# A change to a kernel

A Trainium2 kernel in raw Bass. Each change is traced through the code before it is run; then its result is given, and at the end why.

## The inputs

From the reference program:

~~~python
D_MODEL = 1024
BATCH = 1
SEQ = 128
DEPTH = 1
DEC_BATCH = 1
DEC_SEQ = 512
PAST_LEN = 128
GRID_W = 64
N_FOUR_GROUPS = 4
FOUR_GROUP = 128
FOUR_W = N_FOUR_GROUPS * FOUR_GROUP
N_HEADS = 4
HEAD_K = 128
HEAD_V = 128
HGRN_K_W = N_HEADS * HEAD_K
HGRN_V_W = N_HEADS * HEAD_V
D_FF = 2816
CHUNK = 32
N_MOD = 9
EPS = 1e-6
IN_COLS = FOUR_W + 3 * HGRN_K_W + 2 * HGRN_V_W + 2 * D_MODEL
kernel_name = "hybrid_fnet_hgrn2_macaron_diffusion_step"
_drawn_inputs = setup_inputs
def setup_inputs(seed: int = 0) -> dict:
    key = jax.random.key(seed)
    ks = jax.random.split(key, 17)
    n = jax.random.normal
    f32 = jnp.float32
    return {
        "x_prompt": n(ks[0], (BATCH, SEQ, D_MODEL), f32),
        "x_sample": n(ks[1], (DEC_BATCH, DEC_SEQ, D_MODEL), f32),
        "state_hgrn": 0.5 * n(ks[2], (DEC_BATCH, DEPTH, 2, N_HEADS, HEAD_K, HEAD_V), f32),
        "c": n(ks[3], (DEC_BATCH, D_MODEL), f32),
        "c_ctx": n(ks[4], (D_MODEL,), f32),
        "w_mod": 0.5 * D_MODEL ** -0.5 * n(ks[5], (DEPTH, D_MODEL, N_MOD * D_MODEL), f32),
        "b_mod": 0.01 * n(ks[6], (DEPTH, N_MOD * D_MODEL), f32),
        "norm_pre": 1.0 + 0.05 * n(ks[7], (DEPTH, 3, D_MODEL), f32),
        "norm_post": 1.0 + 0.05 * n(ks[8], (DEPTH, 3, D_MODEL), f32),
        "ffn_w_in": D_MODEL ** -0.5 * n(ks[9], (DEPTH, 2, D_MODEL, 2 * D_FF), f32),
        "ffn_w_out": D_FF ** -0.5 * n(ks[10], (DEPTH, 2, D_FF, D_MODEL), f32),
        "w_in": D_MODEL ** -0.5 * n(ks[11], (DEPTH, D_MODEL, IN_COLS), f32),
        "w_four": FOUR_W ** -0.5 * n(ks[12], (DEPTH, FOUR_W, D_MODEL), f32),
        "hgrn_gain": 1.0 + 0.05 * n(ks[13], (DEPTH, HGRN_V_W), f32),
        "w_hgrn": HGRN_V_W ** -0.5 * n(ks[14], (DEPTH, HGRN_V_W, D_MODEL), f32),
        "w_out": D_MODEL ** -0.5 * n(ks[15], (DEPTH, D_MODEL, D_MODEL), f32),
        "lb_logits": 0.5 * n(ks[16], (DEPTH + 1, 2, HGRN_K_W), f32),
    }
def setup_inputs(seed=0):
    import zlib
    import numpy as np
    out = dict(_drawn_inputs(seed))
    spreads = {}
    factors = {'state_hgrn': 8.0, 'norm_post': 3.451, 'hgrn_gain': 6.248}
    for name, (base, spread) in spreads.items():
        noise = np.random.default_rng([zlib.crc32(name.encode()), seed]).standard_normal(out[name].shape)
        drawn = base * np.exp(spread * noise) if base else spread * noise
        out[name] = __import__('jax').numpy.asarray(drawn.astype(out[name].dtype))
    for name, factor in factors.items():
        out[name] = (out[name] * factor).astype(out[name].dtype)
    return out
~~~

## The kernel

This version passes the check below. Parts that the changes do not touch are left out, as marked.

~~~python
import concourse.bass as bass
from concourse import mybir
P = 128
D = 1024
KT = D // P
CTX, LAT = 128, 512
T = CTX + LAT
HALF = T // 2
QT = T // 4
NCH = T // P
DFF = 2816
FT = DFF // P
NH = 4
NMOD = 9
EPS = 1e-6
TB = T * 4
W_IN_GATES = 3072
fp32 = mybir.dt.float32
fp32r = mybir.dt.float32r
u8 = mybir.dt.uint8
ACT = mybir.ActivationFunctionType
ALU = mybir.AluOpType
PHASES = [
    ("ffn0_in", FT, [1, 1]),
    ("ffn0_out", KT // 2, [1] * 6),
    ("mix_heads", NH // 2, [1] * 10),
    ("mix_u", NH // 2, [1, 1]),
    ("mix_merge", KT // 2, [1, 1, 2, 1, 1, 2]),
    ("mix_out", KT // 2, [1, 1]),
    ("ffn1_in", FT, [1, 1]),
    ("ffn1_out", KT // 2, [1] * 6),
]
MOD_EARLY = 4
MOD_LATE = NMOD * D // 512 - MOD_EARLY
MOD_AFTER = (3, 5, 6, 7)
MOD_LATE_FREE = MOD_LATE
HEAD_COLS = [512, 1024, 1536, 2048, 2560]
KEYS = [(0, 0), (0, 1), (0, 2), (0, 3), (1, 0), (1, 2), (1, 3), (1, 4)]
OUT_SPLIT = [(0, 8), (8, 7), (15, 7)]
class Phase:
    def __init__(self, slabs, dmas, bodies, kinds):
        self.base, self.raw0, self.bodies, self.kinds = slabs, list(dmas), bodies, kinds
        self.per = len(kinds)
        self.raw_per = [16 * sum(k for n, k in enumerate(kinds) if n % 2 == s) for s in (0, 1)]
    def slab(self, body, pos):
        return body * self.per + (self.base + pos)
    def raw_need(self, body, pos):
        body, pos = body + pos // self.per, pos % self.per
        s = pos % 2
        within = 16 * sum(k for n, k in enumerate(self.kinds[:pos + 1]) if n % 2 == s)
        return body * self.raw_per[s] + (self.raw0[s] + within)
def plan():
    out, slabs, dmas = {}, 0, [0, 0]
    for name, bodies, kinds in PHASES:
        ph = Phase(slabs, dmas, bodies, kinds)
        out[name] = ph
        slabs += bodies * ph.per
        dmas = [dmas[s] + bodies * ph.raw_per[s] for s in (0, 1)]
    return out, slabs
def hybrid_step_kernel(nc, x_prompt, x_sample, state_hgrn, c, c_ctx, w_mod, b_mod, norm_pre, norm_post,
                       ffn_w_in, ffn_w_out, w_in, w_four, hgrn_gain, w_hgrn, w_out, lb_logits,
                       t_const, t_dft, t_mask, y_prompt, y_sample, new_state):
    PLAN, NSLAB = plan()
    top = [(nc.sbuf_base + 31) // 32 * 32]
    def place(name, shape, dtype, at=None):
        size = mybir.dt.size(dtype)
        for n in shape[1:]:
            size *= n
        if at is None:
            at = top[0]
            top[0] = (at + size + 31) // 32 * 32
        return nc.alloc_sbuf_tensor_at(name, shape, dtype, offset=at)
    XT = place("XT", [P, KT, T], fp32)
# ... lines 74 to 76 left out
    Y = place("Y", [P, KT, T], fp32, at=h_at)
    mid_at = top[0]
    Mhi = place("Mhi", [P, FT, T], fp32r)
    Mlo = place("Mlo", [P, FT, T], fp32r)
    raw = [place(f"raw{s}", [P, KT, P], fp32) for s in (0, 1)]
    Whi = [place(f"Whi{s}", [P, KT, P], fp32r) for s in (0, 1)]
    Wlo = [place(f"Wlo{s}", [P, KT, P], fp32r) for s in (0, 1)]
    TT = [place(f"TT{s}", [P, T], fp32) for s in (0, 1, 2)]
    ident = place("ident", [P, P + 32], fp32)
    ones_d = place("ones_d", [P, P], fp32)
    SEL = place("SEL", [P, 4, P], fp32)
    RQ = place("RQ", [P, QT], fp32)
    VA = place("VA", [P, 120], fp32)
    VB = place("VB", [P, 36], fp32)
    MV = place("MV", [P, NMOD * KT, 2], fp32)
    Avec = place("Avec", [P, 3, KT, 2], fp32)
    Gvec = place("Gvec", [P, 3, KT, 2], fp32)
    LB = place("LB", [P, 5, 8], fp32)
    mask = place("mask", [P, 7, P], u8)
    assert top[0] <= nc.sbuf_usable_end, (top[0], nc.sbuf_usable_end)
    def tile_at(n):
        return mid_at + n * TB
# ... lines 99 to 103 left out
    modw = [place(f"modw{s}", [P, KT, 512], fp32, at=tile_at(11) + 16384 * s) for s in range(4)]
# ... lines 105 to 107 left out
    SW = [place(f"SW{s}", [P, KT, 32], fp32, at=late_at[1] + 16384 + 1024 * s) for s in (0, 1)]
    S2 = place("S2", [P, KT, 62], fp32, at=late_at[1] + 16384 + 2048)
    BT = [place(f"BT{s}", [P, T], fp32, at=tile_at(n)) for s, n in enumerate((37, 38, 39, 40, 41, 42))]
    BH = BT[3:6]
    OUTB = place("OUTB", [P, NCH, D], fp32, at=tile_at(0))
    Yhi = place("Yhi", [P, NH, T], fp32r, at=tile_at(0))
    Ylo = place("Ylo", [P, NH, T], fp32r, at=tile_at(4))
    UT = [place(f"UT{g}", [P, NCH, P], fp32, at=tile_at(18 + 4 * g)) for g in range(NH)]
    VRI = [place(f"VRI{g}", [P, 2, T], fp32, at=tile_at(n)) for g, n in enumerate((32, 34, 37, 40))]
    DFTS = place("DFTS", [P, 512], fp32, at=tile_at(36))
    DFTL = [[place(f"DFTL{part}{a}", [P, 512], fp32, at=tile_at(16 + 8 * part + 4 * (a // 2) + a % 2))
             for a in range(4)] for part in range(2)]
    QD = place("QD", [P, 2, NH, T], fp32, at=tile_at(8))
    KD = place("KD", [P, 2, NH, T], fp32, at=tile_at(16))
    FD = place("FD", [P, 2, NH, T], fp32, at=tile_at(24))
    VT = place("VT", [P, NCH, 512], fp32, at=tile_at(32))
    GT = place("GT", [P, NH, T], fp32, at=tile_at(36))
    AT = place("AT", [P, T], fp32, at=tile_at(0))
    KX = [place(f"KX{n}", [P, T], fp32, at=tile_at(1 + n)) for n in range(2)]
    OSQ = place("OSQ", [P, T], fp32, at=tile_at(3))
    OT = place("OT", [P, T], fp32, at=tile_at(7))
    maskf = place("maskf", [P, 7, P], fp32, at=tile_at(4))
    KTOK = place("KTOK", [P, 8, P], fp32, at=tile_at(40))
    SV = place("SV", [P, 2, 4, P], fp32, at=tile_at(40) + 4096)
    SO = place("SO", [P, 2, P], fp32, at=tile_at(40) + 8192)
# ... lines 133 to 136 left out
    PP = [nc.alloc_psum_tensor(f"PP{n}", [P, 2, 512], fp32) for n in range(4)]
    def halves(n):
        return PP[n][:, :, 0:HALF]
    def flat(n):
        return PP[n][:, :, :].rearrange("p a b -> p (a b)")
    def two(ap):
        return ap.rearrange("p (a b) -> p a b", a=2)
    sems = {}
    def sem(name):
        if name not in sems:
            sems[name] = nc.alloc_semaphore(name)
        return sems[name]
    raw_full = [sem("raw_full0"), sem("raw_full1")]
    hi_done, lo_done = sem("hi_done"), sem("lo_done")
    slab_done = sem("slab_done")
    TOK = [(0, 0, CTX), (1, CTX, T)]
    def level_ap(tensor, hd, first, tokens, h):
        base = tensor[:, 0, hd, first:first + tokens]
        return bass.AP(base.tensor, base.offset,
                       [[2 * NH * T, P], [2 * h, tokens // (2 * h)], [NH * T + h, 2], [1, h]])
    POOL_TILES = (0, 2, 4, 5)
    def x_new_need(b, n):
        if n in POOL_TILES:
            return sem("x_new_pool"), b * len(POOL_TILES) + POOL_TILES.index(n) + 1
        others = [m for m in range(KT) if m not in POOL_TILES]
        return sem("x_new_dve"), b * len(others) + others.index(n) + 1
    def pair_of(hd, lev):
        return 2 + (hd + lev) % 2
# ... lines 165 to 167 left out
    def _(sp):
# ... lines 169 to 179 left out
        for i in range(4):
            sp.dma_start(modw[i][:, :, :], wm[:, :, i * 512:(i + 1) * 512]).then_inc(sem(f"modw_in{i}"), 16)
        def load(ph, body, pos, parts, first=False):
            if not first:
                sp.wait_ge(lo_done, ph.slab(body, pos) - 1)
            for k0, kn, src in parts:
                sp.dma_start(raw[pos % 2][:, k0:k0 + kn, :], src).then_inc(raw_full[pos % 2], 16)
        def col(ap, start):
            return ap[:, :, bass.ds(start, P)]
        def ffn_in_pair(ph, w, j, first=False):
            load(ph, j, 0, [(0, KT, col(w, j * P))], first)
            load(ph, j, 1, [(0, KT, col(w, j * P + DFF))], first)
        def load_mod(i, s):
            sp.dma_start(modl[s][:, :, :], wm[:, :, bass.ds(i * 512, 512)]).then_inc(sem(f"modl_in{s}"), 16)
        def load_ffn_in(f):
            ph = PLAN[f"ffn{f}_in"]
            w = ffn_w_in[0, f].rearrange("(k p) n -> p k n", p=P)
            if f == 0:
                ffn_in_pair(ph, w, 0, first=True)
                sp.wait_ge(sem("mod_mm"), MOD_EARLY)
                sp.wait_ge(sem("h_ready"), KT)
                load_mod(MOD_EARLY, 0)
                load_mod(MOD_EARLY + 1, 1)
                with sp.Fori(0, MOD_LATE // 2 - 1) as jj:
                    for s in range(2):
                        ffn_in_pair(ph, w, jj * 2 + (1 + s))
                        sp.wait_ge(sem("mod_mm"), jj * 2 + (MOD_EARLY + s + 1))
                        load_mod(jj * 2 + (MOD_EARLY + 2 + s), s)
                with sp.Fori(MOD_LATE - 1, FT) as j:
# ... lines 209 to 212 left out
        def load_ffn_out(f):
            ph = PLAN[f"ffn{f}_out"]
            w = ffn_w_out[0, f].rearrange("(k p) n -> p k n", p=P)
            with sp.Fori(0, ph.bodies) as j:
                for n2 in range(2):
                    for s, (k0, kn) in enumerate(OUT_SPLIT):
                        load(ph, j, 3 * n2 + s, [(0, kn, w[:, k0:k0 + kn, bass.ds(j * 2 * P + n2 * P, P)])])
# ... lines 220 to 222 left out
        ph = PLAN["mix_heads"]
# ... lines 224 to 227 left out
        ph = PLAN["mix_u"]
# ... lines 229 to 231 left out
        ph = PLAN["mix_merge"]
# ... lines 233 to 240 left out
        ph = PLAN["mix_out"]
# ... lines 242 to 255 left out
    def _(pool):
        def split_lo(first, count):
            with pool.Fori(0, count // 2) as j:
                for s in range(2):
                    pool.wait_ge(hi_done, j * 2 + (first + s + 1))
                    nc.gpsimd.tensor_tensor(Wlo[s][:, :, :], raw[s][:, :, :], Whi[s][:, :, :].bitcast(fp32),
                                            ALU.subtract).then_inc(lo_done, 1)
        def boundary(b):
            for n in POOL_TILES:
                pool.wait_ge(sem("y_scaled"), b * KT + n + 1)
                nc.gpsimd.tensor_tensor(XT[:, n, :], XT[:, n, :], BT[n % 6][:, :], ALU.add)\
                    .then_inc(sem("x_new_pool"), 1)
        first = 0
        for b, name in enumerate(("mix_heads", "ffn1_in", None)):
            until = PLAN[name].base + 2 if name else NSLAB
            split_lo(first, until - first)
            boundary(b)
            first = until
    @block.tensor
    def _(pe):
        mm = nc.tensor.matmul
        def slab(ph, body, pos, rhs, outs, k_total=KT, first_slab=True, last_slab=True):
            pe.wait_ge(lo_done, ph.slab(body, pos) + 1)
            s = pos % 2
            count = {}
            last = None
            for k, ((hi, lo), out) in enumerate(zip(rhs, outs)):
                n = outs.count(out)
                seen = count.get(out, 0)
                count[out] = seen + 1
                for a, (w, x) in enumerate(((Whi[s], hi), (Whi[s], lo), (Wlo[s], hi))):
                    for half in range(2):
                        last = mm(PP[out][:, half, 0:HALF], w[:, k, :], x[:, half * HALF:(half + 1) * HALF],
                                  start=first_slab and seen == 0 and a == 0,
                                  stop=last_slab and seen == n - 1 and a == 2)
            last.then_inc(slab_done, 1)
        def first_slabs(ph, tiles, ready, before):
            for s in range(2):
                pe.wait_ge(lo_done, ph.slab(0, s) + 1)
            for k in range(KT):
                pe.wait_ge(sem(ready), before + k + 1)
                hi, lo = tiles[k]
                for s in range(2):
                    for a, (w, x) in enumerate(((Whi[s], hi), (Whi[s], lo), (Wlo[s], hi))):
                        for half in range(2):
                            m = mm(PP[s][:, half, 0:HALF], w[:, k, :], x[:, half * HALF:(half + 1) * HALF],
                                   start=k == 0 and a == 0, stop=k == KT - 1 and a == 2)
                    if k == KT - 1:
                        m.then_inc(slab_done, 1)
        h_tiles = [(Hhi[:, k, :], Hlo[:, k, :]) for k in range(KT)]
        def stat(src, pr, one, first=True, last=True):
            for q in range(4):
                m = mm(PP[pr][32 * q:32 * q + 32, 0, 0:QT], one[:, 0:32], src[:, q * QT:(q + 1) * QT],
                       start=first, stop=last)
            return m
        def spread(pr):
            for q in range(4):
                at = q % 2 * QT
                m = mm(PP[pr][:, q // 2, at:at + QT], SEL[:, q, :], RQ[:, :], start=True, stop=True)
            return m
        def spread_x(b):
            pe.wait_ge(sem("x_rstd"), b + 1)
            spread(2).then_inc(sem("x_spread"), 1)
        def transpose(out, in_):
            k = in_.shape[0]
            return nc.tensor.transpose(out, in_, ident[0:k, 0:k])
# ... lines 322 to 324 left out
        transpose(PP[2][:, 1, 0:36], rowsB[:, :]).then_inc(sem("vec_T"), 1)
        pe.wait_ge(sem("x_in"), 32)
        pe.wait_ge(sem("ones_set"), 2)
        def mod_slab(w, vec, first=False):
            for k in range(KT):
                q = k % 4
                m = mm(PP[3][32 * q:32 * q + 32, 0, :], vec(k), w[:, k, :], start=first and k < 4,
                       stop=k >= 4, skip_group_check=not first)
            m.then_inc(sem("mod_mm"), 1)
        def fold_mod(i, rows):
            pe.wait_ge(sem("modrow"), i + 1)
            for q in range(4):
                at = i * P + q * 32
                m = mm(PP[3][:, 1, at:at + 32], rows[:, q * P:(q + 1) * P], ident[:, P:P + 32],
                       start=True, stop=True)
            m.then_inc(sem("mod_fold"), 1)
        for n in range(KT):
            if n >= 2:
                pe.wait_ge(sem("x_sq"), n - 1)
            for ch in range(NCH):
                m = transpose(flat(n % 2)[:, ch * P:(ch + 1) * P], xtok[:, ch, n * P:(n + 1) * P])
            m.then_inc(sem("x_T"), 1)
            if n >= 1:
                pe.wait_ge(sem("x_sq"), n)
                stat(TT[(n - 1) % 2], 2, ones_d, n == 1, False).then_inc(sem("x_stat"), 1)
            if n in MOD_AFTER:
                i = MOD_AFTER.index(n)
                pe.wait_ge(sem(f"modw_in{i}"), 16)
                pe.wait_ge(sem("silu_c"), 2)
                mod_slab(modw[i], lambda k: S2[:, k, 30 - 2 * i:62 - 2 * i], i == 0)
        pe.wait_ge(sem("x_sq"), KT)
        stat(TT[(KT - 1) % 2], 2, ones_d, False, True).then_inc(sem("x_stat"), 1)
        spread_x(0)
        fold_mod(0, modrow)
        def ffn_in(f):
            ph = PLAN[f"ffn{f}_in"]
            def step(j, mod=None, first=False):
                if mod is not None:
                    jj, s = mod
                    pe.wait_ge(sem(f"modl_in{s}"), jj * 16 + 16)
                    pe.wait_ge(sem("sw_set"), j + 1)
                    mod_slab(modl[s], lambda k: SW[s][:, k, :], first)
                if first:
                    return
                pe.wait_ge(sem("gate_ready"), j + (f * FT + 1))
                slab(ph, j, 0, h_tiles, [0] * KT)
                pe.wait_ge(sem("hid_ready"), j + (f * FT + 1))
                slab(ph, j, 1, h_tiles, [1] * KT)
            first_slabs(ph, h_tiles, "h_ready", 2 * f * KT)
            if f == 0:
                pe.wait_ge(sem("modrow"), 1)
                step(0, (0, 0), first=True)
                step(1, (0, 1))
                with pe.Fori(1, MOD_LATE // 2) as jj:
                    for s in range(2):
                        step(jj * 2 + s, (jj, s))
                step(MOD_LATE)
                fold_mod(1, modrowl)
                with pe.Fori(MOD_LATE + 1, FT) as j:
                    step(j)
            else:
                with pe.Fori(1, FT) as j:
                    step(j)
        def ffn_out(f, y0):
            ph = PLAN[f"ffn{f}_out"]
            with pe.Fori(0, ph.bodies) as j:
                for n2 in range(2):
                    pe.wait_ge(sem("y_sq"), j * 2 + (y0 + n2 + 1))
                    for s, (k0, kn) in enumerate(OUT_SPLIT):
                        pe.wait_ge(sem("mid_lo"), f * FT + k0 + kn + 1)
                        slab(ph, j, 3 * n2 + s, [(Mhi[:, k, :], Mlo[:, k, :]) for k in range(k0, k0 + kn)],
                             [n2] * kn, first_slab=s == 0, last_slab=s == 2)
        def boundary(b, y0, last=False):
            pe.wait_ge(sem("acc_done"), y0 + KT + 2)
            stat(TT[2], 3, ones_d).then_inc(sem("y_stat"), 1)
# ... lines 400 to 416 left out
        boundary(0, 0)
        heads, first = PLAN["mix_heads"], PLAN["mix_heads"].base
        def quarter(i, part):
            s = i % 2
# ... lines 421 to 423 left out
            for k in (2 * part, 2 * part + 1):
                hi, lo = h_tiles[k]
                for a, (w, x) in enumerate(((Whi[s], hi), (Whi[s], lo), (Wlo[s], hi))):
                    for half in range(2):
                        m = mm(PP[s][:, half, 0:HALF], w[:, k, :], x[:, half * HALF:(half + 1) * HALF],
# ... lines 429 to 431 left out
        def token_major(i):
            s = i % 2
            pe.wait_ge(sem("t_ready"), i + 1)
            for ch in range(NCH):
                m = transpose(flat(s)[:, ch * P:(ch + 1) * P], TT[s][:, ch * P:(ch + 1) * P])
            m.then_inc(sem("tok_T"), 1)
        def diagonal(hd):
            pe.wait_ge(sem("ks_ready"), hd + 1)
            if hd:
                pe.wait_ge(sem("o_std"), hd)
            for ch in range(NCH):
                cols = slice(ch * P, (ch + 1) * P)
                m = mm(flat(pair_of(hd, 0))[:, cols], KX[0][:, cols], QD[:, 0, hd, cols], start=True, stop=True)
            m.then_inc(sem("lev_mm"), 1)
        def level(hd, lev):
# ... lines 447 to 455 left out
            for ch in range(NCH):
                m = mm(flat(pair_of(hd, lev))[:, ch * P:(ch + 1) * P], KX[lev % 2][:, ch * P:(ch + 1) * P],
                       level_ap(QD, hd, ch * P, P, 1 << (lev - 1)), start=True, stop=True)
            m.then_inc(sem("lev_mm"), 1)
        def keys_to_tokens(hd):
            pe.wait_ge(sem("upd_done"), 8 * hd + 8)
            pe.wait_ge(sem("at_done"), 7 * hd + 6)
            for e, (d, ch) in enumerate(KEYS):
                m = transpose(flat(pair_of(hd, 0))[:, e * P:(e + 1) * P], KD[:, d, hd, ch * P:(ch + 1) * P])
            m.then_inc(sem("kT"), 1)
        def key_values(hd):
            pe.wait_ge(sem("ktok"), hd + 1)
            pe.wait_ge(sem("t_free"), 5 * hd + 4 + 2)
            pe.wait_ge(sem("at_done"), 7 * hd + 7)
            for e, (d, ch) in enumerate(KEYS):
                m = mm(flat(pair_of(hd, 1))[:, e * P:(e + 1) * P], KTOK[:, e, :], VT[:, ch, hd * P:(hd + 1) * P],
                       start=True, stop=True)
            m.then_inc(sem("kv_mm"), 1)
        def outputs(hd):
            pe.wait_ge(sem("sv_done"), hd + 1)
            for ch in range(NCH):
                out = flat(pair_of(hd, 0))[:, ch * P:(ch + 1) * P]
                m = mm(out, VT[:, ch, hd * P:(hd + 1) * P], AT[:, ch * P:(ch + 1) * P], start=True, stop=ch == 0)
                if ch:
                    mm(out, SV[:, 0, ch - 1, :], QD[:, 1, hd, ch * P:(ch + 1) * P], start=False, stop=False)
                    m = mm(out, SV[:, 1, 4 - ch, :], QD[:, 0, hd, ch * P:(ch + 1) * P], start=False, stop=True)
            m.then_inc(sem("o_mm"), 1)
        def output_stat(hd):
            pe.wait_ge(sem("o_sq"), hd + 1)
            stat(OSQ, pair_of(hd, 1), ones_d).then_inc(sem("o_stat"), 1)
        def output_spread(hd):
            pe.wait_ge(sem("o_rstd"), hd + 1)
            spread(pair_of(hd, 0)).then_inc(sem("o_spread"), 1)
        first_slabs(heads, h_tiles, "h_ready", KT)
        for h in range(NH + 1):
            for t in range(20 if h < NH else 16):
                if h or t >= 8:
                    quarter(5 * h + t // 4, t % 4)
                if h and t % 2 and t <= 11:
                    level(h - 1, (t + 3) // 2)
                if h and t == 12:
                    keys_to_tokens(h - 1)
                if h and t == 13:
# ... lines 499 to 519 left out
        def pos_dft(g):
            if g >= 2:
                pe.wait_ge(sem("v_re"), g - 1)
                pe.wait_ge(sem("v_im"), g - 1)
            pr, bank = 2 * (g % 2), g % 2
            mm(PP[pr][:, 0, 0:P], UT[g][:, 0, :], DFTS[:, 256:384], start=True, stop=True)
            mm(PP[pr][:, 0, P:2 * P], UT[g][:, 0, :], DFTS[:, 384:512], start=True, stop=True)
            for part, out in ((0, PP[pr][:, 1, :]), (1, PP[1][:, bank, :])):
                for a in range(4):
                    m = mm(out, UT[g][:, 1 + a, :], DFTL[part][a][:, :], start=a == 0, stop=a == 3)
            m.then_inc(sem("v_ready"), 1)
        def ch_dft(g):
            pe.wait_ge(sem("v_re"), g + 1)
            pe.wait_ge(sem("v_im"), g + 1)
            if g:
                pe.wait_ge(sem("ylo_done"), g)
            for half in range(2):
                cols = slice(half * HALF, (half + 1) * HALF)
                mm(PP[3][:, half, 0:HALF], DFTS[:, 0:P], VRI[g][:, 0, cols], start=True, stop=False)
                m = mm(PP[3][:, half, 0:HALF], DFTS[:, P:2 * P], VRI[g][:, 1, cols], start=False, stop=True)
            m.then_inc(sem("yf_ready"), 1)
        pos_dft(0)
# ... lines 542 to 548 left out
        ph = PLAN["mix_merge"]
        fh = [(Yhi[:, k, :], Ylo[:, k, :]) for k in range(NH)] + [(Ohi[:, k, :], Olo[:, k, :]) for k in range(NH)]
        with pe.Fori(0, ph.bodies) as j:
            for n2 in range(2):
                pe.wait_ge(sem("ga_ready"), j * 2 + (n2 + 1))
                slab(ph, j, 3 * n2, h_tiles, [0] * KT)
                pe.wait_ge(sem("gb_ready"), j * 2 + (n2 + 1))
                slab(ph, j, 3 * n2 + 1, h_tiles, [1] * KT)
                pe.wait_ge(sem("ylo_done"), NH)
                pe.wait_ge(sem("o_done"), NH)
                pe.wait_ge(sem("branch_b"), j * 2 + (n2 + 1))
                slab(ph, j, 3 * n2 + 2, fh, [2] * NH + [3] * NH)
        ph = PLAN["mix_out"]
        mg = [(MGhi[:, k, :], MGlo[:, k, :]) for k in range(KT)]
        pe.wait_ge(sem("ga_ready"), KT + 1)
        pe.wait_ge(sem("gb_ready"), KT + 1)
        first_slabs(ph, mg, "mg_done", 1)
        with pe.Fori(1, ph.bodies) as j:
            for s in range(2):
                pe.wait_ge(sem("y_sq"), j * 2 + (KT + s + 1))
                slab(ph, j, s, mg, [s] * KT)
        boundary(1, KT)
        ffn_in(1)
        ffn_out(1, 2 * KT)
        boundary(2, 2 * KT, last=True)
    @block.scalar
    def _(act):
        A = nc.scalar.activation
        def rms(pr, features=D):
            return A(RQ[:, :], PP[pr][:, 0, 0:QT], ACT.Sqrt, bias=EPS, scale=float(D // features))
        def split_hi(ph, body, pos):
            act.wait_ge(raw_full[pos % 2], ph.raw_need(body, pos + 2))
            A(Whi[pos % 2][:, :, :], raw[pos % 2][:, :, :], ACT.Copy).then_inc(hi_done, 1)
        def slab_wait(ph, body, pos):
            act.wait_ge(slab_done, ph.slab(body, pos) + 1)
        act.wait_ge(sem("vec_T"), 2)
        act.wait_ge(sem("s2_zero"), 1)
        A(VA[:, :], PP[2][:, 0, 0:120], ACT.Copy).then_inc(sem("vec_evac"), 1)
        A(VB[:, :], PP[2][:, 1, 0:36], ACT.Copy).then_inc(sem("vec_evac"), 1)
        A(TT[2][:, 1:2], PP[2][:, 0, 0:1], ACT.Copy).then_inc(sem("gate_ready"), 1)
        A(TT[2][:, 2:3], PP[2][:, 0, 0:1], ACT.Copy).then_inc(sem("mid_hi"), 1)
        A(TT[2][:, 3:4], PP[2][:, 0, 0:1], ACT.Copy).then_inc(sem("ga_ready"), 1)
        A(TT[2][:, 4:5], PP[2][:, 0, 0:1], ACT.Copy).then_inc(sem("gb_ready"), 1)
        A(TT[2][:, 5:6], PP[2][:, 0, 0:1], ACT.Copy).then_inc(sem("y_sq"), 2)
        A(S2[:, :, 30], PP[2][:, 1, 28:36], ACT.Silu).then_inc(sem("silu_c"), 1)
        A(S2[:, :, 31], PP[2][:, 1, 20:28], ACT.Silu).then_inc(sem("silu_c"), 1)
        act.wait_ge(sem("lb_max"), 1)
        A(LB[:, 1:3, :], LB[:, 1:3, :], ACT.Exp).then_inc(sem("lb_exp"), 1)
# ... lines 597 to 604 left out
        def mod_rows(slabs, rows):
            act.wait_ge(sem("mod_mm"), slabs)
            A(rows[:, :], PP[3][:, 0, :], ACT.Copy).then_inc(sem("modrow"), 1)
        mod_rows(MOD_EARLY, modrow)
        ph = PLAN["ffn0_in"]
        for s in range(2):
            act.wait_ge(raw_full[s], 16)
            A(Whi[s][:, :, :], raw[s][:, :, :], ACT.Copy).then_inc(hi_done, 1)
        def make_h(b):
# ... lines 614 to 618 left out
            def full(n):
                act.wait_ge(sem("h_scaled"), b * KT + n + 1)
                if n >= 3:
                    act.wait_ge(sem("h_ready"), b * KT + n - 2)
                for cond, t0, t1 in TOK:
                    m = A(BH[n % 3][:, t0:t1], BT[n % 3][:, t0:t1], ACT.Identity,
                          bias=MV[:, 3 * b * KT + n, cond:cond + 1], scale=Avec[:, b, n, cond:cond + 1])
                m.then_inc(sem("h_full"), 1)
# ... lines 627 to 640 left out
                else:
                    act.wait_ge(*x_new_need(b, n))
                    if n >= 2:
                        act.wait_ge(sem("x_stat"), (b + 1) * KT + n - 1)
                    A(TT[n % 2][:, :], XT[:, n, :], ACT.Square).then_inc(sem("x_sq"), 1)
        def ffn_in(f):
            ph = PLAN[f"ffn{f}_in"]
            def step(j):
                slab_wait(ph, j, 0)
                act.wait_ge(sem("hid_ready"), j + (f * FT + 1))
                A(two(TT[0][:, :]), halves(0), ACT.Silu).then_inc(sem("gate_ready"), 1)
                split_hi(ph, j, 0)
                slab_wait(ph, j, 1)
                split_hi(ph, j, 1)
                act.wait_ge(sem("hid_ready"), j + (f * FT + 2))
                A(Mhi[:, bass.ds(j, 1), :], TT[1][:, :].rearrange("p (a b) -> p a b", a=1), ACT.Copy)\
                    .then_inc(sem("mid_hi"), 1)
            if f == 0:
                with act.Fori(0, MOD_LATE) as j:
                    step(j)
                mod_rows(MOD_EARLY + MOD_LATE, modrowl)
                with act.Fori(MOD_LATE, FT) as j:
                    step(j)
            else:
                with act.Fori(0, FT) as j:
                    step(j)
        def evac_y(j, n2, y0):
            b = y0 // KT
            act.wait_ge(sem("acc_done"), j * 2 + (y0 + n2 + 1))
            n = j * 2 + n2
            A(two(TT[n2][:, :]), halves(n2), ACT.Square).then_inc(sem("y_square"), 1)
            for cond, half, c0, c1 in ((0, 0, 0, CTX), (1, 0, CTX, HALF), (1, 1, 0, HALF)):
                m = A(Y[:, bass.ds(n, 1), half * HALF + c0:half * HALF + c1], PP[n2][:, half:half + 1, c0:c1],
                      ACT.Copy, scale=Gvec[:, b, bass.ds(n, 1), cond])
            m.then_inc(sem("y_sq"), 1)
        def ffn_out(f, y0, last=False):
            ph = PLAN[f"ffn{f}_out"]
            bodies = ph.bodies - 1 if last else ph.bodies
            act.wait_ge(sem("mod_set"), 2)
            with act.Fori(0, bodies) as j:
                for n2 in range(2):
                    for s in range(3):
                        slab_wait(ph, j, 3 * n2 + s)
                        split_hi(ph, j, 3 * n2 + s)
                    evac_y(j, n2, y0)
            if last:
                for n2 in range(2):
                    for s in range(3):
                        slab_wait(ph, bodies, 3 * n2 + s)
                        if 3 * n2 + s < 4:
                            split_hi(ph, bodies, 3 * n2 + s)
                    evac_y(bodies, n2, y0)
        make_h(0)
# ... lines 694 to 696 left out
        make_h(1)
        act.wait_ge(sem("h_ready"), 2 * KT)
        act.dma_start(maskf[:, :, :], t_mask).then_inc(sem("mask_in"), 16)
        def fourier_re(g):
            act.wait_ge(sem("v_ready"), g + 1)
            pr = 2 * (g % 2)
            A(VRI[g][:, :, 0:P], PP[pr][:, 0, 0:2 * P].rearrange("p (a b) -> p a b", a=2), ACT.Copy)
            A(VRI[g][:, 0, P:T], PP[pr][:, 1, :], ACT.Copy).then_inc(sem("v_re"), 1)
        def fourier_hi(g):
            act.wait_ge(sem("yf_ready"), g + 1)
            A(two(Yhi[:, g, :]), halves(3), ACT.Copy).then_inc(sem("yhi_done"), 1)
        heads = PLAN["mix_heads"]
        def evac_slab(i):
            s = i % 2
            act.wait_ge(slab_done, heads.base + i + 1)
            act.wait_ge(sem("t_free"), i + 1)
            func = ACT.Copy if i >= 5 * NH or i % 5 == 3 else ACT.Sigmoid
            A(two(TT[s][:, :]), halves(s), func).then_inc(sem("t_ready"), 1)
            split_hi(heads, 0, i)
        def level_keys(hd, lev):
            if lev == 1:
                act.wait_ge(sem("ks_ready"), hd + 1)
                if hd:
                    act.wait_ge(sem("lev_mm"), 8 * hd)
            else:
                act.wait_ge(sem("upd_done"), 8 * hd + lev)
                act.wait_ge(sem("lev_mm"), 8 * hd + lev - 1)
            h = 1 << (lev - 1)
            A(KX[lev % 2][:, :].rearrange("p (b e c) -> p b e c", e=2, c=h), level_ap(KD, hd, 0, T, h),
              ACT.Copy).then_inc(sem("kx_ready"), 1)
        def load_states(hd):
            for d in range(2):
                act.dma_start(SV[:, d, 0, :], state_hgrn[0, 0, d, hd]).then_inc(sem("state_in"), 16)
        def token_keys(hd):
            act.wait_ge(sem("kT"), hd + 1)
            for bank in range(2):
                m = A(KTOK[:, 4 * bank:4 * bank + 4, :],
                      PP[pair_of(hd, 0)][:, bank, :].rearrange("p (a b) -> p a b", a=4), ACT.Copy)
            m.then_inc(sem("ktok"), 1)
        def context_states(hd):
            act.wait_ge(sem("kv_mm"), hd + 1)
            if hd:
                act.wait_ge(sem("state_out"), 32 * hd)
            pr = pair_of(hd, 1)
            A(SO[:, :, :], PP[pr][:, :, 0:P], ACT.Copy).then_inc(sem("so_ready"), 1)
            act.wait_ge(sem("so_ready"), hd + 1)
            for d in range(2):
                act.dma_start(new_state[0, 0, d, hd], SO[:, d, :]).then_inc(sem("state_out"), 16)
        def output_square(hd):
            act.wait_ge(sem("o_mm"), hd + 1)
            A(OSQ[:, :], flat(pair_of(hd, 0))[:, 0:T], ACT.Square).then_inc(sem("o_sq"), 1)
            if hd + 1 < NH:
                load_states(hd + 1)
        def output_std(hd):
            act.wait_ge(sem("o_stat"), hd + 1)
            rms(pair_of(hd, 1), P).then_inc(sem("o_std"), 1)
        def output_hi(hd):
            act.wait_ge(sem("o_full"), hd + 1)
            A(Ohi[:, hd, :], OT[:, :], ACT.Copy).then_inc(sem("o_hi"), 1)
# ... lines 756 to 798 left out
        ph = PLAN["mix_merge"]
# ... lines 800 to 813 left out
        ph = PLAN["mix_out"]
# ... lines 815 to 825 left out
    def _(dve):
        V = nc.vector
        chain = [0]
        def link(ins):
            chain[0] += 1
            ins.then_inc(sem("dve_chain"), 1)
            dve.wait_ge(sem("dve_chain"), chain[0])
        V.memset(S2[:, :, :], 0.0).then_inc(sem("s2_zero"), 1)
        V.memset(ones_d[:, :], 1.0 / D).then_inc(sem("ones_set"), 1)
        link(V.memset(SEL[:, :, :], 0.0))
# ... lines 836 to 838 left out
        V.memset(spare[:, 1:2], 0.0).then_inc(sem("hid_ready"), 1)
        V.memset(spare[:, 6:7], 0.0).then_inc(sem("mid_lo"), 1)
        V.memset(spare[:, 7:8], 0.0).then_inc(sem("mg_done"), 1)
        V.memset(spare[:, 2:3], 0.0).then_inc(sem("mg_ready"), 1)
        V.memset(spare[:, 3:4], 0.0).then_inc(sem("branch_b"), 1)
# ... lines 844 to 854 left out
        def mod_vectors(block_at, t0, slabs):
            for cond in range(2):
                sums = PP[3][:, 1, block_at:block_at + P].rearrange("p (q i c) -> p i q c", q=4, c=2)
                link(V.tensor_tensor(MV[:, t0:t0 + 4 * slabs, cond].rearrange("p (i q) -> p i q", q=4),
                                     sums[:, 0:slabs, :, cond],
                                     VA[:, t0:t0 + 4 * slabs].rearrange("p (i q) -> p i q", q=4), ALU.add))
        def gains(b, pre_part, post_part):
            for cond in range(2):
                sc = MV[:, (3 * b + 1) * KT:(3 * b + 2) * KT, cond]
                gt = MV[:, (3 * b + 2) * KT:(3 * b + 3) * KT, cond]
                pre = VA[:, 72 + b * KT:72 + (b + 1) * KT]
                post = VA[:, 96 + b * KT:96 + (b + 1) * KT]
                if pre_part:
                    link(V.scalar_tensor_tensor(Avec[:, b, :, cond], sc, 1.0, pre, ALU.add, ALU.mult))
                if post_part:
                    link(V.scalar_tensor_tensor(Gvec[:, b, :, cond], gt, 1.0 if b == 1 else 0.5, post,
                                                ALU.mult, ALU.mult))
        def make_h(b):
# ... lines 873 to 880 left out
            def scaled(n):
                if n >= 3:
                    dve.wait_ge(sem("h_full"), b * KT + n - 2)
                V.tensor_tensor(two(BT[n % 3][:, :]), two(XT[:, n, :]), halves(2), ALU.mult).then_inc(sem("h_scaled"), 1)
            for n in range(3):
                scaled(n)
            for n in range(KT):
                dve.wait_ge(sem("h_hi"), b * KT + n + 1)
                V.tensor_tensor(Hlo[:, n, :], BH[n % 3][:, :], Hhi[:, n, :].bitcast(fp32), ALU.subtract)\
                    .then_inc(sem("h_ready"), 1)
                if n + 3 < KT:
                    scaled(n + 3)
# ... lines 893 to 897 left out
            def scaled(n):
                if n >= 6:
                    dve.wait_ge(*x_new_need(b, n - 6))
                V.tensor_tensor(two(BT[n % 6][:, :]), two(Y[:, n, :]), halves(3), ALU.mult)\
                    .then_inc(sem("y_scaled"), 1)
# ... lines 903 to 909 left out
        def ffn_in(f):
            ph = PLAN[f"ffn{f}_in"]
            def step(j):
                dve.wait_ge(slab_done, ph.slab(j, 1) + 1)
                dve.wait_ge(sem("gate_ready"), j + (f * FT + 2))
                dve.wait_ge(sem("mid_hi"), j + (f * FT + 1))
                dve.wait_ge(sem("mid_lo"), j + (f * FT + 1))
                V.tensor_tensor(two(TT[1][:, :]), two(TT[0][:, :]), halves(1), ALU.mult)\
                    .then_inc(sem("hid_ready"), 1)
                dve.wait_ge(sem("mid_hi"), j + (f * FT + 2))
                V.tensor_tensor(Mlo[:, bass.ds(j, 1), :], TT[1][:, :].rearrange("p (a b) -> p a b", a=1),
                                Mhi[:, bass.ds(j, 1), :].bitcast(fp32), ALU.subtract).then_inc(sem("mid_lo"), 1)
            if f == 0:
                def window(i, s):
                    V.tensor_copy(SW[s][:, :, :], S2[:, :, bass.ds(30 - 2 * i if isinstance(i, int) else i * -2 + 30, 32)])\
                        .then_inc(sem("sw_set"), 1)
                dve.wait_ge(sem("silu_c"), 2)
                dve.wait_ge(sem("h_ready"), KT)
                for s in range(2):
                    window(s, s)
                with dve.Fori(0, MOD_LATE // 2) as jj:
                    for s in range(2):
                        step(jj * 2 + s)
                        dve.wait_ge(sem("mod_mm"), jj * 2 + (MOD_EARLY + s + 1))
                        window(jj * 2 + (s + 2), s)
                step(MOD_LATE)
                dve.wait_ge(sem("mod_fold"), 2)
                mod_vectors(P, 2 * KT, MOD_LATE)
                gains(0, False, True)
                gains(1, True, True)
                gains(2, True, True)
                V.memset(LB[:, 0, 0:1], 0.0).then_inc(sem("mod_set"), 1)
                with dve.Fori(MOD_LATE + 1, FT) as j:
                    step(j)
            else:
                with dve.Fori(0, FT) as j:
                    step(j)
        def acc(j, n2, y0):
            dve.wait_ge(sem("y_square"), j * 2 + (y0 + n2 + 1))
            dve.wait_ge(sem("acc_done"), j * 2 + (y0 + n2 + 2))
            V.tensor_tensor(TT[2][:, :], TT[2][:, :], TT[n2][:, :], ALU.add).then_inc(sem("acc_done"), 1)
        def ffn_out(f, y0, last=False):
            ph = PLAN[f"ffn{f}_out"]
            link(V.memset(TT[2][:, :], 0.0))
            bodies = ph.bodies - 1 if last else ph.bodies
            with dve.Fori(0, bodies) as j:
                for n2 in range(2):
                    acc(j, n2, y0)
            if last:
                for n2 in range(2):
                    acc(bodies, n2, y0)
# ... lines 961 to 965 left out
        def fourier_im(g):
            dve.wait_ge(sem("v_ready"), g + 1)
            V.tensor_copy(VRI[g][:, 1, P:T], PP[1][:, g % 2, :]).then_inc(sem("v_im"), 1)
        def fourier_lo(g):
            dve.wait_ge(sem("yhi_done"), g + 1)
            V.tensor_tensor(two(Ylo[:, g, :]), halves(3), two(Yhi[:, g, :]).bitcast(fp32), ALU.subtract)\
                .then_inc(sem("ylo_done"), 1)
# ... lines 973 to 975 left out
        def blocks(tensor, hd, array, h, side):
            return tensor[:, array, hd, :].rearrange("p (b c) -> p b c", c=2 * h)[:, :, side * h:(side + 1) * h]
        def totals(hd, array, h, side):
            ap = blocks(FD, hd, array, h, side)[:, :, 0:1]
            return ap.to_broadcast([P, T // (2 * h), h]) if h > 1 else ap
        def gated(i, dst):
            dve.wait_ge(sem("t_ready"), i + 1)
            V.tensor_tensor(two(dst), two(TT[i % 2][:, :]), halves(i % 2), ALU.mult).then_inc(sem("t_free"), 1)
        def gate_and_keys(i, d):
            hd = i // 5
            dve.wait_ge(sem("t_ready"), i + 1)
            at = d * NH + hd
            link(V.tensor_scalar(FD[:, 1 - d, hd, :], TT[i % 2][:, :], LB[:, 4, at:at + 1], LB[:, 3, at:at + 1],
                                 ALU.mult, ALU.add))
            V.tensor_scalar(KD[:, d, hd, :], FD[:, 1 - d, hd, :], -1.0, 1.0, ALU.mult, ALU.add)\
                .then_inc(sem("t_free"), 1)
            dve.wait_ge(sem("t_free"), i + 3)
        def token_copy(i, dst):
            dve.wait_ge(sem("tok_T"), i // 5 + 1 if i < 5 * NH else i - 4 * NH + 1)
            V.tensor_copy(dst, flat(i % 2)[:, 0:T].rearrange("p (a b) -> p a b", a=NCH)).then_inc(sem("t_free"), 1)
# ... lines 996 to 1028 left out
        def output_gated(hd):
            dve.wait_ge(sem("o_sq"), hd + 1)
            if hd:
                dve.wait_ge(sem("o_done"), hd)
            V.scalar_tensor_tensor(OT[:, :], flat(pair_of(hd, 0))[:, 0:T], VB[:, hd:hd + 1], GT[:, hd, :],
                                   ALU.mult, ALU.mult).then_inc(sem("o_gated"), 1)
            dve.wait_ge(sem("o_std"), hd + 1)
            V.reciprocal(RQ[:, :], RQ[:, :]).then_inc(sem("o_rstd"), 1)
        def output_norm(hd):
            dve.wait_ge(sem("o_spread"), hd + 1)
            dve.wait_ge(sem("o_gated"), hd + 1)
            V.tensor_tensor(two(OT[:, :]), two(OT[:, :]), halves(pair_of(hd, 0)), ALU.mult).then_inc(sem("o_full"), 1)
        def output_lo(hd):
            dve.wait_ge(sem("o_hi"), hd + 1)
            V.tensor_tensor(Olo[:, hd, :], OT[:, :], Ohi[:, hd, :].bitcast(fp32), ALU.subtract)\
                .then_inc(sem("o_done"), 1)
# ... lines 1045 to 1091 left out
        ph = PLAN["mix_merge"]
        with dve.Fori(0, ph.bodies) as j:
            for n2 in range(2):
                dve.wait_ge(slab_done, ph.slab(j, 3 * n2 + 2) + 1)
                dve.wait_ge(sem("gb_ready"), j * 2 + (n2 + 2))
                V.tensor_tensor(two(TT[0][:, :]), two(TT[0][:, :]), halves(2), ALU.mult).then_inc(sem("branch_a"), 1)
                V.tensor_tensor(two(TT[1][:, :]), two(TT[1][:, :]), halves(3), ALU.mult).then_inc(sem("branch_b"), 1)
                dve.wait_ge(sem("branch_a"), j * 2 + (n2 + 1))
                dve.wait_ge(sem("branch_b"), j * 2 + (n2 + 2))
                dve.wait_ge(sem("mg_done"), j * 2 + (n2 + 1))
                V.tensor_tensor(TT[2][:, :], TT[0][:, :], TT[1][:, :], ALU.add).then_inc(sem("mg_ready"), 1)
                dve.wait_ge(sem("mg_hi"), j * 2 + (n2 + 1))
                V.tensor_tensor(MGlo[:, bass.ds(j * 2 + n2, 1), :], TT[2][:, :].rearrange("p (a b) -> p a b", a=1),
                                MGhi[:, bass.ds(j * 2 + n2, 1), :].bitcast(fp32), ALU.subtract)\
                    .then_inc(sem("mg_done"), 1)
        ph = PLAN["mix_out"]
        dve.wait_ge(sem("mg_done"), KT + 1)
        link(V.memset(TT[2][:, :], 0.0))
        with dve.Fori(0, ph.bodies) as j:
# ... lines 1111 to 1119 left out
_INS = ["x_prompt", "x_sample", "state_hgrn", "c", "c_ctx", "w_mod", "b_mod", "norm_pre", "norm_post", "ffn_w_in",
        "ffn_w_out", "w_in", "w_four", "hgrn_gain", "w_hgrn", "w_out", "lb_logits"]
_OUTS = [(1, 128, 1024), (1, 512, 1024), (1, 1, 2, 4, 128, 128)]
# ... lines 1123 to 1137 left out
def kernel(**inputs):
# ... lines 1139 to 1145 left out
    for name, a in feed:
        arrays[f"in_{name}"] = a
        args.append(nc.dram_tensor(f"in_{name}", a.shape, _mybir.dt.from_np(a.dtype), kind="ExternalInput").ap())
    for i, shape in enumerate(_OUTS):
        args.append(nc.dram_tensor(f"out_{i}", shape, _mybir.dt.float32, kind="ExternalOutput").ap())
# ... lines 1151 to 1154 left out
~~~

## The check

Each version is built for the chip and then run in the instruction-level simulator with its race detector on. The run must end, and the outputs must be finite and agree with the reference within bounds. A version can fail by a data race, a semaphore race, a deadlock, NaN or inf, wrong values, a read of memory that it has not written, or a refusal by the build. The simulator fills memory that was never written with NaN and refuses most reads of bytes that still belong to an earlier tile.

## Change 1, to the kernel above

~~~diff
--- before.py
+++ after.py
@@ -32,7 +32,7 @@
 ]
 MOD_EARLY = 4
 MOD_LATE = NMOD * D // 512 - MOD_EARLY
-MOD_AFTER = (3, 5, 6, 7)
+MOD_AFTER = (4, 5, 7, None)
 MOD_LATE_FREE = MOD_LATE
 HEAD_COLS = [512, 1024, 1536, 2048, 2560]
 KEYS = [(0, 0), (0, 1), (0, 2), (0, 3), (1, 0), (1, 2), (1, 3), (1, 4)]
@@ -274,12 +274,14 @@
     @block.tensor
     def _(pe):
         mm = nc.tensor.matmul
-        def slab(ph, body, pos, rhs, outs, k_total=KT, first_slab=True, last_slab=True):
+        def slab(ph, body, pos, rhs, outs, first_slab=True, last_slab=True, ready=None):
             pe.wait_ge(lo_done, ph.slab(body, pos) + 1)
             s = pos % 2
             count = {}
             last = None
             for k, ((hi, lo), out) in enumerate(zip(rhs, outs)):
+                if ready:
+                    pe.wait_ge(sem(ready[0]), ready[1] + k + 1)
                 n = outs.count(out)
                 seen = count.get(out, 0)
                 count[out] = seen + 1
@@ -289,12 +291,12 @@
                                   start=first_slab and seen == 0 and a == 0,
                                   stop=last_slab and seen == n - 1 and a == 2)
             last.then_inc(slab_done, 1)
-        def first_slabs(ph, tiles, ready, before):
+        def first_slabs(ph, b):
             for s in range(2):
                 pe.wait_ge(lo_done, ph.slab(0, s) + 1)
             for k in range(KT):
-                pe.wait_ge(sem(ready), before + k + 1)
-                hi, lo = tiles[k]
+                pe.wait_ge(sem("h_ready"), b * KT + k + 1)
+                hi, lo = h_tiles[k]
                 for s in range(2):
                     for a, (w, x) in enumerate(((Whi[s], hi), (Whi[s], lo), (Wlo[s], hi))):
                         for half in range(2):
@@ -331,6 +333,10 @@
                 m = mm(PP[3][32 * q:32 * q + 32, 0, :], vec(k), w[:, k, :], start=first and k < 4,
                        stop=k >= 4, skip_group_check=not first)
             m.then_inc(sem("mod_mm"), 1)
+        def early_mod(i):
+            pe.wait_ge(sem(f"modw_in{i}"), 16)
+            pe.wait_ge(sem("silu_c"), 2)
+            mod_slab(modw[i], lambda k: S2[:, k, 30 - 2 * i:62 - 2 * i], i == 0)
         def fold_mod(i, rows):
             pe.wait_ge(sem("modrow"), i + 1)
             for q in range(4):
@@ -348,12 +354,10 @@
                 pe.wait_ge(sem("x_sq"), n)
                 stat(TT[(n - 1) % 2], 2, ones_d, n == 1, False).then_inc(sem("x_stat"), 1)
             if n in MOD_AFTER:
-                i = MOD_AFTER.index(n)
-                pe.wait_ge(sem(f"modw_in{i}"), 16)
-                pe.wait_ge(sem("silu_c"), 2)
-                mod_slab(modw[i], lambda k: S2[:, k, 30 - 2 * i:62 - 2 * i], i == 0)
+                early_mod(MOD_AFTER.index(n))
         pe.wait_ge(sem("x_sq"), KT)
         stat(TT[(KT - 1) % 2], 2, ones_d, False, True).then_inc(sem("x_stat"), 1)
+        early_mod(MOD_EARLY - 1)
         spread_x(0)
         fold_mod(0, modrow)
         def ffn_in(f):
@@ -370,7 +374,7 @@
                 slab(ph, j, 0, h_tiles, [0] * KT)
                 pe.wait_ge(sem("hid_ready"), j + (f * FT + 1))
                 slab(ph, j, 1, h_tiles, [1] * KT)
-            first_slabs(ph, h_tiles, "h_ready", 2 * f * KT)
+            first_slabs(ph, 2 * f)
             if f == 0:
                 pe.wait_ge(sem("modrow"), 1)
                 step(0, (0, 0), first=True)
@@ -387,6 +391,7 @@
                     step(j)
         def ffn_out(f, y0):
             ph = PLAN[f"ffn{f}_out"]
+            pe.wait_ge(sem("gate_ready"), (f + 1) * FT + 1)
             with pe.Fori(0, ph.bodies) as j:
                 for n2 in range(2):
                     pe.wait_ge(sem("y_sq"), j * 2 + (y0 + n2 + 1))
@@ -486,7 +491,7 @@
         def output_spread(hd):
             pe.wait_ge(sem("o_rstd"), hd + 1)
             spread(pair_of(hd, 0)).then_inc(sem("o_spread"), 1)
-        first_slabs(heads, h_tiles, "h_ready", KT)
+        first_slabs(heads, 1)
         for h in range(NH + 1):
             for t in range(20 if h < NH else 16):
                 if h or t >= 8:
@@ -562,7 +567,8 @@
         mg = [(MGhi[:, k, :], MGlo[:, k, :]) for k in range(KT)]
         pe.wait_ge(sem("ga_ready"), KT + 1)
         pe.wait_ge(sem("gb_ready"), KT + 1)
-        first_slabs(ph, mg, "mg_done", 1)
+        slab(ph, 0, 0, mg, [0] * KT, ready=("mg_done", 1))
+        slab(ph, 0, 1, mg, [1] * KT)
         with pe.Fori(1, ph.bodies) as j:
             for s in range(2):
                 pe.wait_ge(sem("y_sq"), j * 2 + (KT + s + 1))
@@ -647,9 +653,9 @@
             ph = PLAN[f"ffn{f}_in"]
             def step(j):
                 slab_wait(ph, j, 0)
+                split_hi(ph, j, 0)
                 act.wait_ge(sem("hid_ready"), j + (f * FT + 1))
                 A(two(TT[0][:, :]), halves(0), ACT.Silu).then_inc(sem("gate_ready"), 1)
-                split_hi(ph, j, 0)
                 slab_wait(ph, j, 1)
                 split_hi(ph, j, 1)
                 act.wait_ge(sem("hid_ready"), j + (f * FT + 2))
@@ -709,10 +715,13 @@
         def evac_slab(i):
             s = i % 2
             act.wait_ge(slab_done, heads.base + i + 1)
+            if i < 2:
+                split_hi(heads, 0, i)
             act.wait_ge(sem("t_free"), i + 1)
             func = ACT.Copy if i >= 5 * NH or i % 5 == 3 else ACT.Sigmoid
             A(two(TT[s][:, :]), halves(s), func).then_inc(sem("t_ready"), 1)
-            split_hi(heads, 0, i)
+            if i >= 2:
+                split_hi(heads, 0, i)
         def level_keys(hd, lev):
             if lev == 1:
                 act.wait_ge(sem("ks_ready"), hd + 1)
~~~

### Trace

1. The hunks in order.
 a. `MOD_AFTER` becomes `(4, 5, 7, None)`: when early mod slabs run on the PE (`modw`, `S2`, PP[3] bank 0, `mod_mm`).
 b. `slab` loses `k_total` and gains `ready`, a per-k wait.
 c. `first_slabs(ph, b)` hard-wires `h_ready` and `h_tiles`.
 d. `early_mod(i)` is a new helper; slab 3 now follows the last `stat`.
 e. `ffn_in` calls `first_slabs(ph, 2 * f)`.
 f. `ffn_out` on the PE gains a wait on `gate_ready`.
 g. The heads call becomes `first_slabs(heads, 1)`.
 h. The first body of `mix_out` becomes two `slab` calls (PP[0], PP[1], `mg_done`, `slab_done`).
 i. ScalarE `ffn_in`: `split_hi(ph, j, 0)` moves ahead of the `hid_ready` wait and the Silu.
 j. `evac_slab`: for i < 2, `split_hi` moves ahead of the `t_free` wait and the activation.

2. Hunks a and d, counts. The loop n = 0..7 now runs slab 0 at n=4, slab 1 at n=5 and slab 2 at n=7; None never equals n. Then `early_mod(MOD_EARLY - 1)` runs slab 3. Four increments of `mod_mm` result, and `i == 0` still comes first with `start=first and k < 4`, one start per quadrant of PP[3] bank 0. `mod_rows(MOD_EARLY, modrow)` waits for 4, so it reads a complete sum.

3. Does something lean on the old order, where the eighth `x_stat` followed slab 3? The eighth `x_stat` can now fire with slab 3 still reading `modw[3]`. `modw` covers 65536 bytes from tile 11, which ends at byte 28160 + 65536 = 93696, inside tile 36. The BT tiles start at 37. The h scaling reads `halves(2)`, made by `spread(2)`, which the PE issues after `early_mod(3)`; the skill's TensorE page states that MATMULs start and complete in program order. SP's first `load_mod` waits `mod_mm >= 4`. Mhi tile 11 is written only at ffn step 11. Left-out lines of `make_h` lie between, but RQ is outside that region. PP[2] holds the running statistic and PP[3] the mod rows, so the banks stay apart. No cycle either: `early_mod(3)` needs `modw_in3` (a DMA issued early) and `silu_c` 2, which ScalarE gives before the x work. Closed.

4. Hunks b, c, e and g. `k_total` was never read in the body, and no printed call passes it. `h_tiles` is assigned after `first_slabs` is defined but before its first call, so the closure finds it. `2 * f` gives b = 0 or 2, waits at 0 + k + 1 and 16 + k + 1; heads give 8 + k + 1. All equal the old values.

5. Hunk i, the buffers. `slab_wait(ph, j, 0)` waits for the slab that read Whi[0], Wlo[0], and only then is Whi[0] rewritten. Pool had finished reading the old Whi[0], because PE waited `lo_done` for that slab. Pool then writes Wlo[0] after `hi_done`, still after that `slab_done`. The order of `hi_done` increments is unchanged.

6. Hunk i, deadlock? At j=0 the split needs pair 1 in `raw`. SP loads pair 1 after `mod_mm` 4, `h_ready` 8 and `lo_done >= slab(1,0) - 1 = 1`; all come before step 0's matmuls finish. At j=1, pair 2 needs `mod_mm` 5, from PE's `step(0, ..., first=True)`, which needs `sw_set` 1 and `modl_in0` but no `gate_ready`. At j=7, pair 8 needs `mod_mm` 11, from PE step 6's mod slab, issued before that step's `gate_ready` wait. At j=21 the need rolls into `ffn*_out` slab 0, whose load waits only `lo_done` for an already consumed slab; in ffn0 SP is then past all the mod loads. Nothing in that chain waits for step j's Silu.

7. Hunk i, the lost implication: `lo_done` for the next slab used to imply that Silu had read PP[0]. Inside the loop PE still waits `gate_ready` at j + f*22 + 1 before `slab(ph, j, 0, ...)`, meaning step j-1's Silu: for j=1, f=0 it is 2, the seed plus one. After the loop, `ffn_out` slab 0 writes PP[0] with `mid_lo` at only f*22 + 9, which does not cover j=21. Does hunk f cover it? It waits for (f+1)*22 + 1 = 23 or 45; the seed plus 22 or 44 Silus is exactly that, reached by the last one. PP[1] is first written at n2=1, after the s=2 slab waited `mid_lo` f*22 + 23, behind DVE's last read of `halves(1)`. The implication is replaced.

8. Hunk j. At i=0 `slab_done` is at heads.base + 1, so Whi[0] is free, and the slab-2 load does not depend on `t_ready`. At i=1 the same holds for Whi[1]; the hi order stays 2, 3. The question is whether `quarter(2, ...)` can overwrite PP[0] while ScalarE's evacuation for i=0 reads it, since `lo_done` no longer implies that read. Part of `quarter` (421 to 423) is left out. `gated` reads `halves(i % 2)` on DVE, and `lo_done` never ordered that read before the next use of the pair; only `t_free` counts it. `evac_slab` waits `t_free` i + 1 and `gate_and_keys` waits i + 3 after its own increment, so two seeds exist, and i + 1 means slab i-2 is consumed. A `t_free` guard in `quarter` would cover i=2 and i=3, because `t_free` follows `t_ready`. The line that would settle this is unseen.

9. Hunk j, other consequences. `evac_slab(2)` writes TT[0] after `t_free` 3, unchanged. `split_hi` cannot wait for `t_free` through SP or Pool on any printed line; Pool's `boundary(0)` comes after slab base+1, and h, hence slab 0, needs it complete.

10. Hunk h. `slab(ph, 0, 0, mg, ..., ready=("mg_done", 1))` waits 2, 3, ..., 9; the seed plus eight merges is 9. The second slab needs no wait, since it follows on the same queue. `lo_done` for slab 1 is now waited later, harmlessly. PP[0] and PP[1] are free by `ga_ready` and `gb_ready` KT + 1. The `slab_done` order is 0 then 1.

11. With slab 0 finishing earlier, `evac_y` may run sooner: Square writes TT[0]. The last merge reader of TT[0] precedes the eighth `mg_done`, which slab 0 waited for. Y shares the H space, but h tiles were last read by merge slabs, earlier on PE. ScalarE reads PP[0] while PE writes PP[1], which are separate banks. Whi[0] is rewritten after `slab_done` of slab 0 while PE reads Whi[1]. The wait at j=1, `y_sq` KT + 3, equals two seeds plus eight plus one evacuation. Consistent.

12. Weighing. No new operand or memory appears, and every printed count closes. The riskiest access is the PP[0]/PP[1] overwrite after a split moved ahead of the evacuation. In the FFN it is closed by `pe.wait_ge(sem("gate_ready"), (f + 1) * FT + 1)`. In the heads it rests on an unseen guard in `quarter`, which the DVE read of the same pair calls for. A pass is the forecast, with a data race there as the remaining risk.

Verdict before the run: it passes the check (chance of passing: 85 in 100).

### Result

The version passed the check.

## Why change 1 passed

A near version failed with a data race:

~~~text
PsumBankConflict: PSUM bank conflict (core 0): PE WRITE(PP0) and the earlier Activation READ(PP0) both use PSUM bank 0, partitions 0-31, and nothing orders them: the earlier instruction is Activation instruction #141 and engine PE is only synchronized with Activation instructions through #140.
Prior Instruction I-5012 : ACT Activation wait:S[hid_ready]>=R[Activation_tmp_5003] out=[dt.float32@TT0_61_set:[[640, 128], [1, 640]]] in=[dt.float32@PP0_set:[[1024, 128], [512, 2], [1, 320]], 0, 1, 0] func=ActivationFunctionType.Silu  update:S[gate_ready]++1
[cut]
~~~

From that version to this one:

~~~diff
--- before.py
+++ after.py
@@ -392,4 +392,5 @@
         def ffn_out(f, y0):
             ph = PLAN[f"ffn{f}_out"]
+            pe.wait_ge(sem("gate_ready"), (f + 1) * FT + 1)
             with pe.Fori(0, ph.bodies) as j:
                 for n2 in range(2):
~~~

The weak place is PP[0] at the turn from `ffn_in` to `ffn_out`. With `split_hi(ph, j, 0)` ahead of the Silu on ScalarE, the Whi[0] copy, and so Pool's `lo_done`, no longer implies that the Silu has read `halves(0)`. Inside the loop PE still waits `gate_ready` before each slab 0. After the last step, `ffn_out` slab 0 writes PP[0] behind `lo_done`, an already satisfied `y_sq` and `mid_lo` at `f * FT + 9`, none of which needs step 21's Silu.

The line `pe.wait_ge(sem("gate_ready"), (f + 1) * FT + 1)` closes this. It waits for 23 or 45: one seed plus 22 or 44 Silus, reached only by the last one.

The near version lacks that line alone. Its message names PE WRITE(PP0) against the Silu's READ(PP0), Activation #141, with PE synchronized only through #140, likely the `split_hi` copy before it. The passing kernel before the change was protected by order: Silu first, then the split that feeds `lo_done`.

The rule is the message's: both use PSUM bank 0, partitions 0-31, and nothing orders them. The Trainium skill's PSUM page likewise makes a TensorE write and a ScalarE read overlapping in one bank and quadrant a `PSUM_COLLISION`. The near version on a chip: not run.

The trace in hindsight. The forecast was right. Step 7 decided it: it found the lost implication, computed `mid_lo` 9 as too weak and matched 23 and 45 to the last Silu, exactly the pair the near version's message names. Recounted: pair 8 needs `mod_mm` 11, `mg_done` runs 2 to 9, and `y_sq` at j=1 is 11. Step 8 rested on left-out lines of `quarter` and on inferred `t_free` seeds; the pass shows the checker found no conflict there in its run, without showing which line guards it. Step 11's shared H and Y space and part of step 3 also rest on left-out lines.

To carry over. When a copy that feeds a semaphore chain is moved ahead of a PSUM read on the same engine, list every later writer of that bank that leaned on the chain, including the first slab of the next phase, and check that its waits count up to the last read.
